# A change to a kernel

A Trainium2 kernel in raw Bass. Each change is traced through the code before it is run; then its result is given, and at the end why.

## The inputs

From the reference program:

~~~python
D_MODEL = 1024
BATCH = 1
SEQ = 256
DEPTH = 1
GRID_W = 64
CTX_LEN = 256
N_MIXERS = 2
M_HEADS = 4
M_DV = D_MODEL // M_HEADS
M_DK = M_DV // 2
M_CHUNK = 128
M_PROJ = 2 * M_HEADS * M_DK + 2 * M_HEADS * M_DV + 4 * M_HEADS
F_GROUPS = 8
F_GROUP_DIM = D_MODEL // F_GROUPS
FFN_DIM = 2816
CONV_W = 3
EPS = 1e-6
PLE_DIM = 256
MIX_WIDTH = D_MODEL
GDN_WIDTH = D_MODEL // 2
GDN_HEAD_DIM = 128
GDN_HEADS = GDN_WIDTH // GDN_HEAD_DIM
FOX_WIDTH = MIX_WIDTH - GDN_WIDTH
FOX_HEAD_DIM = 64
FOX_HEADS = FOX_WIDTH // FOX_HEAD_DIM
CONV_WIDTH = 4
CHUNK = 64
Q_BLOCK = 128
D_FF = -(-8 * D_MODEL // (3 * 256)) * 256
IN_SIZES = [3 * GDN_WIDTH, GDN_WIDTH, GDN_HEADS, GDN_HEADS, 3 * FOX_WIDTH, FOX_HEADS]
D_IN = sum(IN_SIZES)
IN_SPLITS = [sum(IN_SIZES[:i + 1]) for i in range(len(IN_SIZES) - 1)]
_drawn_inputs = setup_inputs
def setup_inputs(seed=0):
    out = dict(first_inputs(seed))
    for name, value in second_inputs(seed + 1).items():
        if name != "x":
            out[name + "_2"] = value
    return out
def setup_inputs(seed=0):
    import zlib
    import numpy as np
    out = dict(_drawn_inputs(seed))
    spreads = {}
    factors = {'ffn_conv_b': 6.832, 'ple_norm_w_2': 4.374}
    for name, (base, spread) in spreads.items():
        noise = np.random.default_rng([zlib.crc32(name.encode()), seed]).standard_normal(out[name].shape)
        drawn = base * np.exp(spread * noise) if base else spread * noise
        out[name] = __import__('jax').numpy.asarray(drawn.astype(out[name].dtype))
    for name, factor in factors.items():
        out[name] = (out[name] * factor).astype(out[name].dtype)
    return out
~~~

## The kernel

This version passes the check below. Parts that the changes do not touch are left out, as marked.

~~~python
from contextlib import ExitStack
import concourse.bass as bass
from concourse import mybir
F32 = mybir.dt.float32
F32R = mybir.dt.float32r
ALU = mybir.AluOpType
ACT = mybir.ActivationFunctionType
AX_X = mybir.AxisListType.X
P = 128
T = 256
TT = T // P
D = 1024
KD = D // P
NB = 512
# ... lines 15 to 17 left out
MH, DK, DV = 4, 128, 256
FF = 2816
KF = FF // P
# ... lines 21 to 26 left out
FOX_ORDER = (0, 2, 1, 3)
FH, FD = 8, 64
# ... lines 29 to 34 stand in the diff
    groups, split, at = [], [], {}
    def add(w, k0, nk, c0, ncol, consumer="split"):
        if consumer == "split":
            split.append(len(groups))
        groups.append((w[k0 * P:(k0 + nk) * P, c0:c0 + ncol].rearrange("(k p) n -> p k n", p=P), nk, ncol, consumer))
    def block(name, w, c0, nk=KD, ada_after=()):
# ... lines 41 to 77 left out
        tiles("gdn", w_in, 2 * j * P)
# ... lines 79 to 91 left out
    for n in range(2):
        block("down2", I["w_down_2"][0], n * NB, KF)
    at["ple_p"] = [len(split)]
    add(I["w_ple_proj_2"][0], 0, 2, 0, D)
# ... lines 96 to 109 stand in the diff
            if name not in sems:
# ... lines 111 to 128 stand in the diff
            before = 0
            for stage, n in FAMILY[kind]:
                if stage == name:
                    return before
                before += n
        def sb(scope, name, shape, dt=F32):
            return scope.enter_context(nc.sbuf_tensor(name, shape, dt))
        ps = ctx.enter_context(nc.psum_tensor("ps", [P, 8, NB], F32))
# ... lines 137 to 141 left out
        yg = full[:].rearrange("p k t -> p (k t)").rearrange("p (t n) -> p t n", t=TT)
        h_hi = sb(ctx, "h_hi", [P, KD, T], F32R)
        h_lo = sb(ctx, "h_lo", [P, KD, T], F32R)
        ident = sb(ctx, "ident", [P, P])
# ... lines 146 to 150 left out
        diag = sb(ctx, "diag", [P, 2 * TT, P])
# ... lines 152 to 155 left out
        for name, src in VEC:
# ... lines 157 to 161 left out
        def pcol(name, k):
            return cols[:, bass.ds(col[name] + k, 1)]
# ... lines 164 to 167 left out
        mod2 = sb(ctx, "mod2", [P, 2 * KD])
        mhalf = sb(ctx, "mhalf", [P, 16])
        ss = sb(ctx, "ss", [P, 64])
        rstd = sb(ctx, "rstd", [P, 64])
        junk = sb(ctx, "junk", [P, D])
        tmp = sb(ctx, "tmp", [P, 2, NB])
        with ExitStack() as b1:
            gp1 = sb(b1, "gp1", [P, D])
            gp2 = sb(b1, "gp2", [P, D])
# ... lines 177 to 208 left out
                bias = sb(mx, "bias", [P, 2, NB])
# ... lines 210 to 226 left out
                act_lo = sb(fs, "act_lo", [P, KF, T], F32R)
# ... lines 228 to 282 left out
            pgate = sb(b3, "pgate", [P, TT, D])
        raw_in = [S(f"raw_in{i}") for i in range(RING)]
        hi_ready, lo_ready, group_used = S("hi_ready"), S("lo_ready"), S("group_used")
# ... lines 286 to 302 left out
        def chained(eng, name):
            count = [0]
            def link(ins):
                count[0] += 1
                ins.then_inc(S(name), 1)
                eng.wait_ge(S(name), count[0])
# ... lines 309 to 316 left out
        def _(sp):
# ... lines 318 to 329 left out
            def loads(name, w, halves):
                def step(r, u):
# ... lines 332 to 335 left out
                    for half, c0 in enumerate(starts):
                        s, later = in_round(at[name][2 * u + half], r)
                        sp.wait_ge(lo_ready, s - RING + 1 + 2 * ROUND * later)
                        sp.dma_start(raw_view(split[s]), w[:, bass.ds(c0, 2 * P)].rearrange("(k p) n -> p k n", p=P))\
                            .then_inc(raw_in[split[s] % RING], 16)
                rounds(sp, step)
            first, last = split[at["up"][0]], split[at["up"][-1]]
# ... lines 343 to 345 left out
            loads("up", I["ffn_up_w"][0], (FF, 0))
            for g in range(last + 1, first2):
                load(g)
            loads("gate_up", I["w_gate_up_2"][0], (0, FF))
# ... lines 350 to 362 stand in the diff
            link = chained(pool, "pool_chain")
            def rms_scale(name, c0, n, width, halves=False, apart=TT):
                s = ss[:, c0:c0 + n]
                if halves:
                    link(pool.tensor_tensor(s, s, ss[:, c0 + apart:c0 + apart + n], ALU.add))
                link(pool.tensor_scalar(s, s, 1.0 / width, EPS, ALU.mult, ALU.add))
                pool.tensor_tensor(rstd[:, c0:c0 + n], s, mhalf[:, 0:n], ALU.pow).then_inc(S("rstd"), 1)
# ... lines 370 to 374 left out
            keep(ident[:], ALU.not_equal, [[-1, P]], 1, fill=1.0).then_inc(S("const_ready"), 1)
# ... lines 376 to 419 left out
            weighted_keys(2)
            weighted_keys(3)
# ... lines 422 to 439 stand in the diff
                pool.tensor_tensor(full[:, pair, :], h_hi[:, pair, :].bitcast(F32), h_lo[:, pair, :].bitcast(F32), ALU.add)\
                    .then_inc(S("full_ready"), 1)
            pool.wait_ge(S("x_upd"), 8)
# ... lines 443 to 450 left out
            pool.tensor_tensor(level[:, 0, :], level[:, 0, :], ident[:], ALU.subtract).then_inc(S("level_ready"), 1)
            for i in range(4):
# ... lines 453 to 456 left out
                pool.tensor_tensor(rstd[:, c], s, mhalf[:, 0:GH], ALU.pow).then_inc(S("rstd_l2"), 1)
# ... lines 458 to 485 left out
                    level_of(i + 1)
# ... lines 487 to 497 stand in the diff
        @block.scalar
        def _(act):
            s_next = [0]
            def hi_until(n):
                while s_next[0] < min(n, n_split):
                    s = s_next[0]
                    raw_arrived(act, split[s])
                    if s >= RING:
                        act.wait_ge(group_used, s - RING + 1)
                    act.copy(part_view(w_hi, s), raw_view(split[s])).then_inc(hi_ready, 1)
                    s_next[0] += 1
            def hi_ahead(s0, r, u):
                s, r = in_round(s0 + 2 * u, r)
                raw_arrived(act, split[s], r)
                act.wait_ge(group_used, s - RING + 1 + 2 * ROUND * r)
                act.copy(part_view(w_hi, s), raw_view(split[s])).then_inc(hi_ready, 1)
            def load(dst, src, sem_name):
                act.dma_start(dst, src).then_inc(S(sem_name), 16)
            n_sums = [0]
            def sum_sq(src, c):
# ... lines 518 to 544 stand in the diff
            act.wait_ge(S("vec_T"), 1)
            act.activation(cpad[:, :, 0:2], ps[:, 7, 0:2 * KD].rearrange("p (c k) -> p k c", c=2), ACT.Silu)\
                .then_inc(S("c_ready"), 1)
            load(ctx_tok, I["ctx"][0].rearrange("(t p) n -> p t n", p=P), "ctx_in")
# ... lines 549 to 557 left out
            for i in range(4):
                act.wait_ge(S("tr"), i + 1)
# ... lines 560 to 602 left out
            for h in range(MH):
                act.wait_ge(S("qk_T"), h + 1)
                bank = ps[:, 5 + h % 2, :]
# ... lines 606 to 645 left out
            hi_until(14)
            gate_o(0)
            gate_o(1)
# ... lines 649 to 660 stand in the diff
                j = ROUND * r + u
                act.wait_ge(group_used, U0 + 2 * j + 1)
                act.wait_ge(S("act_full"), j + 1)
                for f in range(2):
                    k = 2 * j + f
                    act.activation(cv[:, u, f, :], ps[:, 2 * u, f * T:(f + 1) * T], ACT.Identity,
                                   bias=pcol("conv_b", k), scale=pcol("conv_w", KF + k)).then_inc(S("conv_mid"), 1)
# ... lines 668 to 671 left out
                act.wait_ge(S("act_full"), ROUND + j + 1)
# ... lines 673 to 682 stand in the diff
            load(wsm[:, :, 8:16], I["w_in_2"][0][:, f0:f0 + FH].rearrange("(k p) n -> p k n", p=P), "small_in")
# ... lines 684 to 690 stand in the diff
                s = at["gdn"][j]
                hi_until(s + 3)
                act.wait_ge(group_used, s + 1)
                for f in range(2):
                    act.activation(r5[:, 2 * j + f, :], ps[:, j % 2, f * T:(f + 1) * T], ACT.Copy,
                                   scale=pcol("conv2", 36 + 2 * j + f)).then_inc(S("conv2_mid"), 1)
# ... lines 697 to 703 left out
            act.activation(sp2[:], sp2[:], ACT.Exp, scale=-1.0).then_inc(S("gate_exp"), 1)
# ... lines 705 to 708 left out
            def fsum_out(i):
                act.wait_ge(S("fsum_mm"), i + 1)
                act.activation(neg_c[:, 2 * i:2 * i + 2, :], ps[:, 7, :].rearrange("p (b t) -> p b t", b=2), ACT.Copy,
                               scale=-1.0).then_inc(S("neg_c_out"), 1)
# ... lines 713 to 823 left out
            def mix_hi(i):
                act.wait_ge(S("tr"), base("tr", "mix") + i + 1)
                k = 2 * MIX_PAIRS[i]
                dst, src = h_hi[:, k:k + 2, :], ps[:, 2 + i, :].rearrange("p (f t) -> p f t", f=2)
                if i < 2:
                    act.copy(dst, src).then_inc(S("hi"), 1)
                else:
                    act.activation(dst, src, ACT.Copy, scale=pcol("gdn_norm", 0)).then_inc(S("hi"), 1)
# ... lines 832 to 837 left out
            for t in range(TT):
                act.wait_ge(S("o_mm"), t + 1)
                for h in range(GH):
# ... lines 841 to 853 stand in the diff
                j = ROUND * r + u
                act.wait_ge(group_used, V0 + 2 * j + 1)
                act.wait_ge(S("act_full"), base("act_full", "gate_up") + j + 1)
# ... lines 857 to 860 left out
                act.wait_ge(S("act_full"), base("act_full", "gate_up") + ROUND + j + 1)
                act.copy(act2_hi[:, bass.ds(2 * j, 2), :], actf2[:, u]).then_inc(S("act_hi_ready"), 1)
            rounds(act, gate_up_step)
            s_next[0] = V0 + 2 * PAIRS + 3
# ... lines 865 to 877 stand in the diff
                    i = TT * n + t
                    if t == 0:
                        act.wait_ge(S("ple_mm"), n + 1)
                    else:
                        act.wait_ge(group_used, at["ple_g"][n] + 2)
# ... lines 883 to 889 stand in the diff
            s_next, a_next = [0], [0]
            def ada2_group():
                i = a_next[0]
                v, n, half = i // 4, i // 2 % 2, i % 2
# ... lines 894 to 906 left out
            def lo_until(n):
                while s_next[0] < min(n, n_split):
                    s = s_next[0]
                    while a_next[0] < len(ada2) and ada2[a_next[0]] < split[s]:
                        ada2_group()
                    dve.wait_ge(hi_ready, s + 1)
                    dve.tensor_tensor(part_view(w_lo, s), raw_view(split[s]), part_view(w_hi, s).bitcast(F32),
                                      ALU.subtract).then_inc(lo_ready, 1)
                    s_next[0] += 1
            def lo_ahead(s0, r, u):
                s, r = in_round(s0 + 2 * u, r)
                dve.wait_ge(hi_ready, s + 1 + 2 * ROUND * r)
                dve.tensor_tensor(part_view(w_lo, s), raw_view(split[s]), part_view(w_hi, s).bitcast(F32),
# ... lines 920 to 953 stand in the diff
                    dve.wait_ge(group_used, at[name][n] + nk)
                    c = slice(n * NB, (n + 1) * NB)
                    for t in range(TT):
                        dve.tensor_tensor(x[:, t, c], x[:, t, c], ps[:, 4 + 2 * n + t, :], ALU.add).then_inc(S("x_upd"), 1)
# ... lines 958 to 960 left out
            def first_diagonals(c):
                dve.wait_ge(S("rstd"), c + 1)
                for t in (TT * c, TT * c + 1):
                    dve.tensor_scalar(diag[:, t, :], ident[:], rstd[:, t:t + 1], None, ALU.mult).then_inc(S("diag"), 1)
# ... lines 965 to 968 left out
            for i in range(4):
                dve.wait_ge(S("tr"), 4 + i + 1)
# ... lines 971 to 982 left out
            gain = cols[:, col["pre_mix"]:col["pre_mix"] + KD].unsqueeze(2).to_broadcast([P, KD, 2])
# ... lines 984 to 986 left out
            for i, (lo, src, pair) in enumerate(first_pairs(h_lo, c_lo)):
# ... lines 988 to 995 left out
                if i:
                    lo, src, hi, pair = pending[i - 1]
                    dve.wait_ge(S("hi"), i)
                    lo_part(lo[:, pair, :], src[:, pair, :], hi[:, pair, :], "hT")
            lo, src, hi, pair = pending[-1]
# ... lines 1001 to 1108 left out
            def gated_head(h):
                dve.wait_ge(S("so_ready"), 4)
                dve.wait_ge(S("rstd"), base("rstd", "head") + h + 1)
                for t in range(TT):
                    c = slice(h * DV, (h + 1) * DV)
                    r = SS["head"] + TT * h + t
                    dve.scalar_tensor_tensor(ymix[:, t, c], hsum[:, t, c], rstd[:, r:r + 1], so[:, t, c], ALU.mult, ALU.mult)\
                        .then_inc(S("y1_ready"), 1)
# ... lines 1117 to 1127 left out
            link(dve.tensor_tensor(mod2[:], ps[:, 2, 0:2 * KD], bias2, ALU.add))
            dve.scalar_tensor_tensor(mod2[:, KD:], mod2[:, KD:], 1.0, cols[:, col["pre_ffn"]:col["pre_ffn"] + KD],
                                     ALU.add, ALU.mult).then_inc(S("mods_out"), 1)
            head_out(2)
# ... lines 1132 to 1147 stand in the diff
            dve.sem_inc(S("act_full"), ROUND)
            lo_until(U0 + 3)
            def up_step(r, u):
# ... lines 1151 to 1163 left out
                dve.wait_ge(group_used, U0 + 2 * j + 2)
# ... lines 1165 to 1168 left out
                lo_part(act_lo[:, pair, :], actf[:, u], act_hi[:, pair, :], "act_lo")
            rounds(dve, up_step)
            s_next[0] = U0 + 2 * PAIRS + 3
# ... lines 1172 to 1184 stand in the diff
                dve.wait_ge(S("conv2_mid"), 2 * j + 2)
                for f in (2 * j, 2 * j + 1):
# ... lines 1187 to 1306 left out
            A0 = at["att_out"][0]
# ... lines 1308 to 1325 left out
            def mix_lo(i):
# ... lines 1327 to 1331 left out
                else:
                    dve.scalar_tensor_tensor(h_lo[:, pair, :], src, pcol("gdn_norm", 0), h_hi[:, pair, :].bitcast(F32),
                                             ALU.mult, ALU.subtract).then_inc(S("hT"), 1)
# ... lines 1335 to 1340 left out
            for t in range(TT):
                dve.wait_ge(S("ss"), base("ss", "gdn") + GH * (t + 1))
                link(dve.tensor_tensor(og[:, t, :], ps[:, (0, 6)[t], :], zs[:, t, :], ALU.mult))
                dve.wait_ge(S("rstd"), base("rstd", "gdn") + t + 1)
                c = SS["gdn"] + GH * t
                dve.tensor_tensor(heads(mix[:, t, 0:GH * GD]), heads(og[:, t, :]), per_head(rstd[:, c:c + GH]), ALU.mult)\
# ... lines 1347 to 1362 stand in the diff
            def gate_up_step(r, u):
                j = ROUND * r + u
                lo_ahead(V0 + 3, r, u)
                dve.wait_ge(S("silu_ready"), PAIRS + j + 1)
                dve.wait_ge(group_used, V0 + 2 * j + 2)
# ... lines 1368 to 1374 left out
            dve.wait_ge(S("p_T"), 1)
            dve.tensor_copy(pT[:].rearrange("p k t -> p (k t)"), ps[:, 6, :]).then_inc(S("pT_ready"), 1)
# ... lines 1377 to 1385 stand in the diff
                for t in range(TT):
                    i = TT * n + t
                    c = slice(n * NB, (n + 1) * NB)
                    dve.wait_ge(S("sig_ready"), i + 1)
                    link(dve.tensor_tensor(pgate[:, t, c], pgate[:, t, c], tmp[:, i % 2, :], ALU.mult))
                    dve.tensor_tensor(x[:, t, c], x[:, t, c], pgate[:, t, c], ALU.add).then_inc(S("x_upd"), 1)
            dve.wait_ge(S("last_in"), 32)
            for t in range(TT):
                dve.wait_ge(S("rstd"), base("rstd", "final") + t + 1)
                dve.scalar_tensor_tensor(pgate[:, t, :], x[:, t, :], rstd[:, SS["final"] + t:SS["final"] + t + 1], gp3[:], ALU.mult, ALU.mult)\
                    .then_inc(S("result"), 1)
        @block.tensor
        def _(pe):
# ... lines 1399 to 1407 left out
            def weights(s):
                pe.wait_ge(lo_ready, s + 1)
                return part_view(w_hi, s), part_view(w_lo, s)
            def token_group(s, g0, nk, source, ready=None):
                a_hi, a_lo, t, bank = source
                hi, lo = part_view(w_hi, s), part_view(w_lo, s)
                tok = slice(t * P, (t + 1) * P)
                k0 = 4 * (s - g0)
                for i, k in enumerate(range(k0, min(k0 + 4, nk))):
                    if ready is not None:
                        ready(k, t)
# ... lines 1419 to 1427 stand in the diff
                            free(i)
                        ins = token_group(s, g0, nk, source, ready)
                        if done is not None and s == last and i < len(sources) - 1:
                            ins.then_inc(S(done), 1)
# ... lines 1432 to 1462 stand in the diff
                n = src.shape[0]
                return pe.transpose(dst, src, ident[0:n, 0:n])
            X0, X1 = (h_hi, h_lo, 0), (h_hi, h_lo, 1)
# ... lines 1466 to 1469 left out
            flip(ps[:, 7, 0:2 * KD], c_rows[:]).then_inc(S("vec_T"), 1)
            def ada1_group(i):
                n, half = i // 2, i % 2
# ... lines 1473 to 1487 left out
            def first_transposed(c, i):
                if c:
                    pe.wait_ge(S("x_out"), i + 1)
                for k in (2 * i, 2 * i + 1):
                    for t in range(TT):
                        if i == 0 and k == 0:
                            pe.wait_ge(S("diag"), TT * c + t + 1)
                        dst = ps[:, 2 + i, k % 2 * T + t * P:k % 2 * T + (t + 1) * P]
# ... lines 1496 to 1623 left out
            def outputs(h):
# ... lines 1625 to 1628 left out
                for d in range(2):
                    pr = prob[:, h, d, :]
                    for t in range(TT):
                        dst = ps[:, 4 + 2 * d + t, 0:DV + 1]
# ... lines 1633 to 1649 left out
            token_block(at["o"][0], [(*X0, 0), (*X1, 1)], free=lambda i: pe.wait_ge(S("v_done"), 4 + i + 1),
                        after_first=lambda: scores(3))
            out_states(0)
            mark("o1")
            token_block(at["o"][1], [(*X0, 2), (*X1, 3)], free=lambda i: pe.wait_ge(S("v_done"), 6 + i + 1),
                        after_first=lambda: out_states(2))
# ... lines 1656 to 1667 left out
            outputs(3)
# ... lines 1669 to 1693 stand in the diff
                pe.wait_ge(ada2_used, len(ada2))
# ... lines 1695 to 1709 stand in the diff
                for t in range(TT):
# ... lines 1711 to 1713 left out
                ins.then_inc(S("sgate_mm"), 1)
# ... lines 1715 to 1721 stand in the diff
                    ins = flip(ps[:, bank, h * GD:(h + 1) * GD], r5[:, 4 * i + h, t * P:(t + 1) * P])
# ... lines 1723 to 1733 left out
            def forget_sums(i):
# ... lines 1735 to 1738 left out
                for b in range(2):
                    f0, f1 = (lf2[:, t, 2 * i + b:2 * i + b + 1].to_broadcast([P, P]) for t in range(TT))
                    c = b * T
                    pe.matmul(ps[:, 7, c:c + P], f0, s_le_t[:], start=True, stop=True)
# ... lines 1743 to 1749 stand in the diff
                elif m == 2:
                    pe.wait_ge(S("fox_v_out"), TT)
# ... lines 1752 to 1758 stand in the diff
            gdn_tiles(1)
# ... lines 1760 to 1801 left out
            def by_token(name, t):
                g0 = at[name][0]
# ... lines 1804 to 1914 left out
            def mix_pair(i):
# ... lines 1916 to 1925 left out
                ins.then_inc(S("tr"), 1)
            def att_out(i, t):
                half, n = i // 2, i % 2
                k0 = 2 * MIX_PAIRS[2 * half]
                hi, lo = weights(at["att_out"][0] + i)
                tok = slice(t * P, (t + 1) * P)
                for kk in range(GH):
                    if n == 0 and t == 0 and kk % 2 == 0:
                        pe.wait_ge(S("hT"), base("hT", "mix") + 2 * half + kk // 2 + 1)
                    ins = mm3(ps[:, OUT_BANKS[n][t], :], (h_hi[:, k0 + kk, tok], h_lo[:, k0 + kk, tok]),
# ... lines 1936 to 1941 stand in the diff
            pe.wait_ge(S("u_out"), 1)
            for h in range(GH):
                hs = slice(h * GD, (h + 1) * GD)
# ... lines 1945 to 1964 left out
            att_out(0, 1)
            att_out(1, 0)
# ... lines 1967 to 1980 stand in the diff
            for k in range(2):
                for t in range(TT):
                    ins = flip(ps[:, 6, k * T + t * P:k * T + (t + 1) * P], p_tok[:, t, k * P:(k + 1) * P])
# ... lines 1984 to 1989 left out
            hi, lo = weights(s)
            for n in range(2):
                for t in range(TT):
                    for k in range(2):
                        tok, c = slice(t * P, (t + 1) * P), slice(n * NB, (n + 1) * NB)
                        ins = mm3(ps[:, 2 * n + t, :], (p_hi[:, k, tok], p_lo[:, k, tok]), (hi[:, k, c], lo[:, k, c]),
# ... lines 1996 to 2002 stand in the diff
                token_block(at["ple_g"][n], [(*X0, 2 * n), (*X1, 2 * n + 1)], ready=hT("norm5") if n == 0 else None,
                            done="ple_mm")
# ... lines 2005 to 2023 left out
~~~

## The check

Each version is built for the chip and then run in the instruction-level simulator with its race detector on. The run must end, and the outputs must be finite and agree with the reference within bounds. A version can fail by a data race, a semaphore race, a deadlock, NaN or inf, wrong values, a read of memory that it has not written, or a refusal by the build. The simulator fills memory that was never written with NaN and refuses most reads of bytes that still belong to an earlier tile. The race detector takes semaphore waits and drains, with what follows from them, as order. Queue order serves between TensorE's matmuls and transposes, except in the row-tile case below; on another engine it does not order a compute instruction's write after an earlier compute instruction's read, whatever the distance. It also counts as data races, when nothing orders them, two engines on one PSUM bank and 32-partition quadrant, reads included; two matmuls from different row tiles of one tiling mode into one bank and quadrant; and two Pool instructions in which different Q7 cores both read or both write the same 16 partitions, the cores being counted from each operand's start partition. A wait on an engine's compute instruction covers its earlier compute instructions. Most reads of SBUF or PSUM bytes last written under another tensor's name are refused, padding included.

## Change 1, to the kernel above

~~~diff
--- before.py
+++ after.py
@@ -29,6 +29,7 @@
 PLE = 256
 LEVELS = (2, 4, 8, 16, 32, 64)
 FOX_STEPS = ((1, None), (2, None), (3, 4), (5, 6), (7, 8), (9, None))
+NORM_BANKS = {"norm2": (0, 1, 6, 7), "norm3": (0, 1, 2, 3), "norm4": (0, 4, 5, 6), "norm5": (4, 5, 6, 7)}
 MIX_PAIRS = (2, 3, 0, 1)
 NEG = -1.0e30
 def plan_groups(I):
@@ -96,14 +97,11 @@
     for n in range(2):
         block("ple_g", I["w_ple_gate_2"][0], n * NB)
     return groups, split, at
-def two_blocks(nc, I, out, STOP=None):
+def two_blocks(nc, I, out):
     groups, split, at = plan_groups(I)
     ada1 = [g for g, x in enumerate(groups) if x[3] == "ada1"]
     ada2 = [g for g, x in enumerate(groups) if x[3] == "ada2"]
     n_split = len(split)
-    last_group = {"A": split[at["o"][1] + 1], "B": split[at["mix_out"][1] + 1], "D": split[at["down"][1] + 5],
-                  "E": split[at["att_out"][0] + 3], None: len(groups) - 1}[STOP]
-    n_split = sum(1 for g in split if g <= last_group)
     with ExitStack() as ctx:
         sems = {}
         def S(name):
@@ -111,18 +109,19 @@
                 sems[name] = ctx.enter_context(nc.semaphore(name))
             return sems[name]
         FAMILY = {
-            "ss": (("norm1", 4), ("head", 8), ("post1", 4), ("norm2", 4), ("post2", 4), ("norm3", 4), ("gdn", 8),
-                   ("norm4", 4), ("norm5", 4), ("final", 4)),
-            "rstd": (("norm1", 2), ("head", 4), ("post1", 1), ("norm2", 1), ("post2", 1), ("norm3", 1), ("gdn", 2),
-                     ("norm4", 1), ("norm5", 1), ("final", 2)),
+            "ss": (("norm1", 4), ("head", 8), ("post1", 8), ("post2", 8), ("gdn", 8), ("norm4", 4), ("norm5", 4),
+                   ("final", 4)),
+            "rstd": (("norm1", 2), ("head", 4), ("post1", 4), ("post2", 4), ("gdn", 2), ("norm4", 2), ("norm5", 2),
+                     ("final", 2)),
+            "t0_done": (("mix_out", 1), ("down", 1), ("att_out", 1)),
             "diag": (("norm1", 4), ("norm2", 2), ("norm3", 2), ("norm4", 2), ("norm5", 2)),
         }
         FAMILY["act_full"] = (("up", ROUND + PAIRS), ("gate_up", ROUND + PAIRS))
         for kind in ("conv_mid", "conv_done", "silu_ready", "act_hi_ready", "act_lo"):
             FAMILY[kind] = (("up", PAIRS), ("gate_up", PAIRS))
-        for kind in ("tr", "hi", "hT"):
-            FAMILY[kind] = tuple((name, KD // 2 if name == "mix" else KD)
-                                 for name in ("norm1", "y1", "norm2", "norm3", "mix", "norm4", "norm5"))
+        for kind, n in (("tr", KD // 2), ("hi", KD), ("hT", KD)):
+            FAMILY[kind] = (("norm1", KD), ("y1", n), ("norm2", n), ("norm3", n), ("mix", KD // 2), ("norm4", n),
+                            ("norm5", n))
         SS = {"norm1": 0, "head": 4, "post1": 12, "norm2": 16, "post2": 20, "norm3": 24, "l2": 28, "gdn": 44,
               "norm4": 52, "norm5": 56, "final": 60}
         def base(kind, name):
@@ -350,13 +349,8 @@
             for g in range(last2 + 1, len(groups)):
                 load(g)
             for t in range(TT):
-                if STOP:
-                    if STOP != "A":
-                        sp.wait_ge(S("x_upd"), {"B": 4, "D": 8, "E": 12}[STOP])
-                    sp.dma_start(out[0, t * P:(t + 1) * P, :], x[:, t, :]).then_inc(S("out_done"), 16)
-                else:
-                    sp.wait_ge(S("result"), t + 1)
-                    sp.dma_start(out[0, t * P:(t + 1) * P, :], pgate[:, t, :]).then_inc(S("out_done"), 16)
+                sp.wait_ge(S("result"), t + 1)
+                sp.dma_start(out[0, t * P:(t + 1) * P, :], pgate[:, t, :]).then_inc(S("out_done"), 16)
             sp.wait_ge(S("out_done"), 16 * TT)
         @block.gpsimd
         def _(pool):
@@ -422,18 +416,14 @@
             for h in range(MH):
                 pool.wait_ge(S("ss"), base("ss", "head") + TT * (h + 1))
                 rms_scale("head", SS["head"] + TT * h, TT, DV)
-            pool.wait_ge(S("ss"), base("ss", "post1") + 4)
-            rms_scale("post1", SS["post1"], TT, D, halves=True)
-            if STOP == "B":
-                return
-            pool.wait_ge(S("ss"), base("ss", "norm2") + 4)
-            rms_scale("norm2", SS["norm2"], TT, D, halves=True)
-            pool.wait_ge(S("ss"), base("ss", "post2") + 4)
-            rms_scale("post2", SS["post2"], TT, D, halves=True)
-            if STOP == "D":
-                return
-            pool.wait_ge(S("ss"), base("ss", "norm3") + 4)
-            rms_scale("norm3", SS["norm3"], TT, D, halves=True)
+            def post_norm(post, norm):
+                for t in range(TT):
+                    pool.wait_ge(S("ss"), base("ss", post) + 3 * (t + 1))
+                    rms_scale(post, SS[post] + t, 1, D, halves=True)
+                    pool.wait_ge(S("ss"), base("ss", post) + 3 * (t + 1) + 2)
+                    rms_scale(norm, SS[norm] + t, 1, D, halves=True)
+            post_norm("post1", "norm2")
+            post_norm("post2", "norm3")
             for i in range(4):
                 pair = slice(2 * i, 2 * i + 2)
                 pool.wait_ge(S("hT"), base("hT", "norm3") + 2 * i + 2)
@@ -487,11 +477,10 @@
             for t in range(TT):
                 pool.wait_ge(S("ss"), base("ss", "gdn") + GH * (t + 1))
                 rms_scale("gdn", SS["gdn"] + GH * t, GH, GD)
-            if STOP == "E":
-                return
-            for name in ("norm4", "norm5"):
-                pool.wait_ge(S("ss"), base("ss", name) + 4)
-                rms_scale(name, SS[name], TT, D, halves=True)
+            for name, counts in (("norm4", (2, 4)), ("norm5", (3, 4))):
+                for t in range(TT):
+                    pool.wait_ge(S("ss"), base("ss", name) + counts[t])
+                    rms_scale(name, SS[name] + t, 1, D, halves=True)
             for t in range(TT):
                 pool.wait_ge(S("ss"), base("ss", "final") + TT + t + 1)
                 rms_scale("final", SS["final"] + t, 1, D, halves=True)
@@ -518,27 +507,33 @@
                 n_sums[0] += 1
                 act.activation(junk[:, 0:src.shape[-1]], src, ACT.Square, accum_out=ss[:, c:c + 1]).then_inc(S("ss"), 1)
                 act.wait_ge(S("ss"), n_sums[0])
-            def norm(name, updates, by_token):
-                for i in range(4):
-                    t, n = (i // 2, i % 2) if by_token else (i % 2, i // 2)
-                    act.wait_ge(S("x_upd"), updates + i + 1)
-                    sum_sq(x[:, t, n * NB:(n + 1) * NB], SS[name] + TT * n + t)
-            def post(name, product):
+            def norm_half(name, updates, i, t, n):
+                act.wait_ge(S("x_upd"), updates + i + 1)
+                sum_sq(x[:, t, n * NB:(n + 1) * NB], SS[name] + TT * n + t)
+            def post_norm(post, norm, product, bank0, updates):
                 for n in range(2):
                     done = at[product][n] + at[product][1] - at[product][0]
-                    hi_until(done + 2)
-                    act.wait_ge(group_used, done)
+                    hi_until(done + 2 - n)
                     for t in range(TT):
-                        sum_sq(ps[:, 4 + 2 * n + t, :], SS[name] + TT * n + t)
-            def hi_T(name, bank0=0, scale=None, shift=None):
-                for k in range(KD):
-                    act.wait_ge(S("tr"), base("tr", name) + k + 1)
-                    src = ps[:, bank0 + k % 4, 0:T]
-                    if shift is None:
-                        ins = act.activation(h_hi[:, k, :], src, ACT.Copy, scale=scale(k))
-                    else:
-                        ins = act.activation(h_hi[:, k, :], src, ACT.Identity, scale=scale(k), bias=shift(k))
-                    ins.then_inc(S("hi"), 1)
+                        if n == 1 and t == 0:
+                            act.wait_ge(S("t0_done"), base("t0_done", product) + 1)
+                        else:
+                            act.wait_ge(group_used, done)
+                        sum_sq(ps[:, bank0 + 2 * n + t, :], SS[post] + TT * n + t)
+                        if n == 1:
+                            for half in range(2):
+                                norm_half(norm, updates, 2 * t + half, t, half)
+                hi_until(done + 2)
+            def hi_T(name, banks, scale, shift=None, pairs=range(KD // 2)):
+                for i in pairs:
+                    act.wait_ge(S("tr"), base("tr", name) + i + 1)
+                    for k in (2 * i, 2 * i + 1):
+                        src = ps[:, banks[i], k % 2 * T:(k % 2 + 1) * T]
+                        if shift is None:
+                            ins = act.activation(h_hi[:, k, :], src, ACT.Copy, scale=scale(k))
+                        else:
+                            ins = act.activation(h_hi[:, k, :], src, ACT.Identity, scale=scale(k), bias=shift(k))
+                        ins.then_inc(S("hi"), 1)
             load(c_rows[KD:, :], I["c_ctx"].rearrange("(k p) -> k p", p=P), "c_in")
             load(x[:], I["x"][0].rearrange("(t p) n -> p t n", p=P), "x_in")
             act.wait_ge(S("const_ready"), 1)
@@ -649,12 +644,9 @@
             hi_until(15)
             for h in range(MH):
                 head_squares(h)
-            hi_T("y1", scale=lambda k: pcol("m_norm", k))
-            post("post1", "mix_out")
-            if STOP == "B":
-                return
-            norm("norm2", 0, True)
-            hi_T("norm2", scale=lambda k: mod2[:, KD + k:KD + k + 1], shift=lambda k: mod2[:, k:k + 1])
+            hi_T("y1", (0, 1, 0, 1), lambda k: pcol("m_norm", k))
+            post_norm("post1", "norm2", "mix_out", 2, 0)
+            hi_T("norm2", NORM_BANKS["norm2"], scale=lambda k: mod2[:, KD + k:KD + k + 1], shift=lambda k: mod2[:, k:k + 1])
             U0 = at["up"][0]
             hi_until(U0 + 3)
             def up_step(r, u):
@@ -673,10 +665,7 @@
                 act.copy(act_hi[:, bass.ds(2 * j, 2), :], actf[:, u]).then_inc(S("act_hi_ready"), 1)
             rounds(act, up_step)
             s_next[0] = U0 + 2 * PAIRS + 3
-            post("post2", "down")
-            if STOP == "D":
-                return
-            norm("norm3", 4, True)
+            post_norm("post2", "norm3", "down", 4, 4)
             load(wsm[:, :, 0:8], I["w_in_2"][0][:, 4 * GH * GD:4 * GH * GD + 2 * GH].rearrange("(k p) n -> p k n", p=P),
                  "small_in")
             f0 = 4 * GH * GD + 2 * GH + 3 * FH * FD
@@ -684,7 +673,7 @@
             load(gprm[:, 0:4], I["dt_bias_2"][0].partition_broadcast(P), "small_in")
             load(gprm[:, 4:8], I["a_log_2"][0].partition_broadcast(P), "small_in")
             load(gprm[:, 8:16], I["fox_f_bias_2"][0].partition_broadcast(P), "small_in")
-            hi_T("norm3", scale=lambda k: pcol("attn_norm", k))
+            hi_T("norm3", NORM_BANKS["norm3"], lambda k: pcol("attn_norm", k))
             G0 = at["gdn"][0]
             hi_until(G0 + 3)
             def gdn_mid(j):
@@ -841,13 +830,13 @@
                     sum_sq(ps[:, (0, 6)[t], h * GD:(h + 1) * GD], SS["gdn"] + GH * t + h)
             mix_hi(2)
             mix_hi(3)
+            hi_until(at["att_out"][0] + 5)
+            for i in range(4):
+                norm_half("norm4", 8, i, i // 2, i % 2)
             hi_until(at["att_out"][0] + 6)
-            if STOP == "E":
-                return
-            norm("norm4", 8, False)
             load(p_tok[:], I["p_2"][0, 0].rearrange("(t p) n -> p t n", p=P), "last_in")
             load(gp3[:], I["final_norm_w_2"].partition_broadcast(P), "last_in")
-            hi_T("norm4", scale=lambda k: pcol("ffn_norm", k))
+            hi_T("norm4", NORM_BANKS["norm4"], lambda k: pcol("ffn_norm", k))
             V0 = at["gate_up"][0]
             hi_until(V0 + 3)
             def gate_up_step(r, u):
@@ -865,13 +854,14 @@
             act.wait_ge(S("pT_ready"), 1)
             act.copy(p_hi[:], pT[:]).then_inc(S("p_hi"), 1)
             hi_until(at["down2"][1] + 6 + 2)
-            norm("norm5", 12, False)
+            for i in range(4):
+                norm_half("norm5", 12, i, i % 2, i // 2)
             hi_until(at["ple_p"][0] + 3)
             act.wait_ge(group_used, at["ple_p"][0] + 1)
             for n in range(2):
                 for t in range(TT):
                     bank_out(pgate[:, t, n * NB:(n + 1) * NB], 2 * n + t, "p_out")
-            hi_T("norm5", 4, scale=lambda k: pcol("ple_norm", k))
+            hi_T("norm5", NORM_BANKS["norm5"], lambda k: pcol("ple_norm", k))
             for n in range(2):
                 hi_until(at["ple_g"][n] + 4)
                 for t in range(TT):
@@ -883,7 +873,8 @@
                     if i >= 2:
                         act.wait_ge(S("x_upd"), 16 + i - 1)
                     bank_out(tmp[:, i % 2, :], i, "sig_ready", ACT.Sigmoid)
-            norm("final", 16, False)
+            for i in range(4):
+                norm_half("final", 16, i, i % 2, i // 2)
         @block.vector
         def _(dve):
             link = chained(dve, "dve_chain")
@@ -920,34 +911,36 @@
                                   ALU.subtract).then_inc(lo_ready, 1)
             def lo_part(lo, src, hi, want):
                 dve.tensor_tensor(lo, src, hi.bitcast(F32), ALU.subtract).then_inc(S(want), 1)
-            def transposed(name, scale, shift=None, bank0=0):
+            def transposed(name, banks, scale, shift=None):
                 for k in range(KD):
                     dve.wait_ge(S("hi"), base("hi", name) + k + 1)
-                    src, hi = ps[:, bank0 + k % 4, 0:T], h_hi[:, k, :].bitcast(F32)
+                    src, hi = ps[:, banks[k // 2], k % 2 * T:(k % 2 + 1) * T], h_hi[:, k, :].bitcast(F32)
                     if shift:
                         link(dve.tensor_scalar(full[:, k, :], src, scale(k), shift(k), ALU.mult, ALU.add))
                         ins = dve.tensor_tensor(h_lo[:, k, :], full[:, k, :], hi, ALU.subtract)
                     else:
                         ins = dve.scalar_tensor_tensor(h_lo[:, k, :], src, scale(k), hi, ALU.mult, ALU.subtract)
                     ins.then_inc(S("hT"), 1)
-            def diagonal(name):
-                dve.wait_ge(S("rstd"), base("rstd", name) + 1)
-                for t in range(TT):
-                    c = SS[name] + t
-                    dve.tensor_scalar(diag[:, t, :], ident[:], rstd[:, c:c + 1], None, ALU.mult).then_inc(S("diag"), 1)
-            def post_residual(name, gain):
-                for n in range(2):
-                    for t in range(TT):
-                        dve.wait_ge(S("ss"), base("ss", name) + TT * n + t + 1)
-                        c = slice(n * NB, (n + 1) * NB)
-                        link(dve.tensor_tensor(yg[:, t, c], ps[:, 4 + 2 * n + t, :], gain[:, c], ALU.mult))
-                dve.wait_ge(S("rstd"), base("rstd", name) + 1)
-                for t in range(TT):
+            def diagonal(name, t, count):
+                dve.wait_ge(S("rstd"), count)
+                c = SS[name] + t
+                dve.tensor_scalar(diag[:, t, :], ident[:], rstd[:, c:c + 1], None, ALU.mult).then_inc(S("diag"), 1)
+            def post_norm(post, norm, gain, bank0):
+                def gained(n, t, count):
+                    dve.wait_ge(S("ss"), base("ss", post) + count)
+                    c = slice(n * NB, (n + 1) * NB)
+                    link(dve.tensor_tensor(yg[:, t, c], ps[:, bank0 + 2 * n + t, :], gain[:, c], ALU.mult))
+                gained(0, 0, 1)
+                gained(0, 1, 2)
+                for t in range(TT):
+                    gained(1, t, 3 * (t + 1))
+                    dve.wait_ge(S("rstd"), base("rstd", post) + 2 * t + 1)
                     for n in range(2):
                         c = slice(n * NB, (n + 1) * NB)
-                        r = SS[name] + t
+                        r = SS[post] + t
                         dve.scalar_tensor_tensor(x[:, t, c], yg[:, t, c], rstd[:, r:r + 1], x[:, t, c], ALU.mult, ALU.add)\
                             .then_inc(S("x_upd"), 1)
+                    diagonal(norm, t, base("rstd", post) + 2 * t + 2)
             def residual(name, nk):
                 for n in range(2):
                     lo_until(at[name][n] + nk + 2)
@@ -1132,16 +1125,13 @@
             lo_until(15)
             gated_head(0)
             gated_head(1)
+            gated_head(2)
             head_out(3)
-            gated_head(2)
             gated_head(3)
-            transposed("y1", lambda k: pcol("m_norm", k))
-            lo_until(at["mix_out"][1] + 4)
-            post_residual("post1", gp1)
-            if STOP == "B":
-                return
-            diagonal("norm2")
-            transposed("norm2", lambda k: mod2[:, KD + k:KD + k + 1], lambda k: mod2[:, k:k + 1])
+            transposed("y1", (0, 1, 0, 1), lambda k: pcol("m_norm", k))
+            lo_until(at["mix_out"][1] + 3)
+            post_norm("post1", "norm2", gp1, 2)
+            transposed("norm2", NORM_BANKS["norm2"], lambda k: mod2[:, KD + k:KD + k + 1], lambda k: mod2[:, k:k + 1])
             def up_half(u):
                 return ps[:, 2 * u + 1, :].rearrange("p (f t) -> p f t", f=2)
             U0 = at["up"][0]
@@ -1172,13 +1162,9 @@
             lo_until(at["down"][1] + 2)
             dve.wait_ge(S("ada_sum"), 3)
             times_gate(0, gp2)
-            lo_until(at["down"][1] + 6)
-            post_residual("post2", gp2)
-            if STOP == "D":
-                return
             lo_until(at["down"][1] + 6 + 1)
-            diagonal("norm3")
-            transposed("norm3", lambda k: pcol("attn_norm", k))
+            post_norm("post2", "norm3", gp2, 4)
+            transposed("norm3", NORM_BANKS["norm3"], lambda k: pcol("attn_norm", k))
             G0 = at["gdn"][0]
             def gdn(j):
                 lo_until(at["gdn"][j] + 3)
@@ -1347,16 +1333,18 @@
                     .then_inc(S("mix_ready"), 1)
             mix_lo(2)
             mix_lo(3)
-            for n in range(2):
-                lo_until(A0 + 5 + n)
-                dve.wait_ge(group_used, A0 + 3 + n)
-                c = slice(n * NB, (n + 1) * NB)
-                for t in range(TT):
+            lo_until(A0 + 5)
+            for t in range(TT):
+                if t == 0:
+                    dve.wait_ge(S("t0_done"), base("t0_done", "att_out") + 1)
+                else:
+                    dve.wait_ge(group_used, A0 + 4)
+                for n in range(2):
+                    c = slice(n * NB, (n + 1) * NB)
                     dve.tensor_tensor(x[:, t, c], x[:, t, c], ps[:, OUT_BANKS[n][t], :], ALU.add).then_inc(S("x_upd"), 1)
-            if STOP == "E":
-                return
-            diagonal("norm4")
-            transposed("norm4", lambda k: pcol("ffn_norm", k))
+            for t in range(TT):
+                diagonal("norm4", t, base("rstd", "norm4") + t + 1)
+            transposed("norm4", NORM_BANKS["norm4"], lambda k: pcol("ffn_norm", k))
             V0 = at["gate_up"][0]
             dve.sem_inc(S("act_full"), ROUND)
             lo_until(V0 + 3)
@@ -1377,9 +1365,9 @@
             dve.wait_ge(S("p_hi"), 1)
             lo_part(p_lo[:], pT[:], p_hi[:], "p_lo")
             residual("down2", 6)
-            lo_until(at["ple_p"][0] + 3)
-            diagonal("norm5")
-            transposed("norm5", lambda k: pcol("ple_norm", k), bank0=4)
+            for t in range(TT):
+                diagonal("norm5", t, base("rstd", "norm5") + t + 1)
+            transposed("norm5", NORM_BANKS["norm5"], lambda k: pcol("ple_norm", k))
             lo_until(n_split)
             dve.wait_ge(S("p_out"), 4)
             for n in range(2):
@@ -1419,9 +1407,10 @@
                     ins = mm3(ps[:, bank, :], (a_hi[:, k, tok], a_lo[:, k, tok]), (hi[:, i, :], lo[:, i, :]),
                               k == 0, k == nk - 1)
                 return ins
-            def token_block(g0, sources, nk=KD, after_first=None, ready=None, free=None, done=None):
+            def token_block(g0, sources, nk=KD, after_first=None, ready=None, free=None, done=None, tail=None):
                 last = g0 + (nk + 3) // 4 - 1
-                for s in range(g0, last + 1):
+                together = range(g0, last - 1 if tail else last + 1)
+                for s in together:
                     weights(s)
                     for i, source in enumerate(sources):
                         if free is not None and s == g0:
@@ -1432,31 +1421,37 @@
                     ins.then_inc(group_used, 1)
                     if after_first is not None and s == g0:
                         after_first()
-            def feature_tiles(s, bank, r=0):
+                if tail:
+                    for i, source in enumerate(sources):
+                        for s in (last - 1, last):
+                            weights(s)
+                            ins = token_group(s, g0, nk, source, ready)
+                            if i == len(sources) - 1:
+                                ins.then_inc(group_used, 1)
+                            elif s == last:
+                                ins.then_inc(S("t0_done"), 1)
+            def feature_tiles(s, bank, r=0, ready=None):
                 s, r = in_round(s, r)
                 pe.wait_ge(lo_ready, s + 1 + 2 * ROUND * r)
                 hi, lo = part_view(w_hi, s), part_view(w_lo, s)
                 for f in range(2):
                     fs_ = slice(f * P, (f + 1) * P)
                     for k in range(KD):
+                        if ready is not None and f == 0:
+                            ready(k)
                         ins = mm3(ps[:, bank, f * T:(f + 1) * T], (hi[:, k, fs_], lo[:, k, fs_]),
                                   (h_hi[:, k, :], h_lo[:, k, :]), k == 0, k == KD - 1)
                 ins.then_inc(group_used, 1)
-            def transposed(name, src, by_diag, bank0=0, ready=None):
-                for k in range(KD):
-                    if k >= 4:
-                        pe.wait_ge(S("hT"), base("hT", name) + k - 3)
-                    if ready is not None:
-                        ready(k)
-                    for t in range(TT):
-                        if by_diag and k == 0:
-                            pe.wait_ge(S("diag"), base("diag", name) + t + 1)
-                        dst = ps[:, bank0 + k % 4, t * P:(t + 1) * P]
-                        if by_diag:
-                            ins = pe.matmul(dst, src[:, t, k * P:(k + 1) * P], diag[:, t, :], start=True, stop=True)
-                        else:
-                            ins = pe.transpose(dst, src[:, t, k * P:(k + 1) * P], ident[:])
-                    ins.then_inc(S("tr"), 1)
+            def transposed(name):
+                for t in range(TT):
+                    pe.wait_ge(S("diag"), base("diag", name) + t + 1)
+                    for k in range(KD):
+                        dst = ps[:, NORM_BANKS[name][k // 2], k % 2 * T + t * P:k % 2 * T + (t + 1) * P]
+                        ins = pe.matmul(dst, x[:, t, k * P:(k + 1) * P], diag[:, t, :], start=True, stop=True)
+                        if t == TT - 1 and k % 2:
+                            ins.then_inc(S("tr"), 1)
+            def pair_of(name):
+                return lambda k: pe.wait_ge(S("hT"), base("hT", name) + max(k + 1, 2))
             def hT(name):
                 return lambda k, t: pe.wait_ge(S("hT"), base("hT", name) + k + 1) if t == 0 else None
             def flip(dst, src):
@@ -1669,25 +1664,33 @@
             mark("gv+out23")
             pe.wait_ge(S("o_done"), 4)
             pe.wait_ge(S("mods_out"), 3)
-            transposed("y1", ymix, False, ready=lambda k: pe.wait_ge(S("y1_ready"), TT * (k // 2 + 1)))
+            def y_pair(h):
+                pe.wait_ge(S("y1_ready"), TT * (h + 1))
+                if h >= 2:
+                    pe.wait_ge(S("hT"), base("hT", "y1") + 2 * (h - 1))
+                for f in range(2):
+                    for t in range(TT):
+                        k = 2 * h + f
+                        ins = flip(ps[:, h % 2, f * T + t * P:f * T + (t + 1) * P], ymix[:, t, k * P:(k + 1) * P])
+                ins.then_inc(S("tr"), 1)
+            for h in range(MH - 1):
+                y_pair(h)
+            token_block(at["mix_out"][0], [(*X0, 2), (*X1, 3)], ready=hT("y1"), after_first=lambda: y_pair(MH - 1))
             mark("mix_out")
             pe.wait_ge(S("h_sum"), 2 * MH)
-            for n in range(2):
-                token_block(at["mix_out"][n], [(*X0, 4 + 2 * n), (*X1, 5 + 2 * n)], ready=hT("y1") if n == 0 else None)
-            if STOP == "B":
-                return
+            token_block(at["mix_out"][1], [(*X0, 4), (*X1, 5)], tail="t0_done")
             def ffn(name, norm):
-                pe.wait_ge(S("hT"), base("hT", norm) + KD)
                 def step(r, u):
                     pe.wait_ge(S("act_full"), base("act_full", name) + ROUND * r + u + 1)
                     for half in range(2):
-                        feature_tiles(at[name][2 * u + half], 2 * u + half, r)
+                        feature_tiles(at[name][2 * u + half], 2 * u + half, r, pair_of(norm) if u == half == 0 else None)
                 rounds(pe, step)
             def second(name, first, hi, lo, before_last=None):
                 pe.wait_ge(S("act_full"), base("act_full", first) + PAIRS + ROUND - 2)
                 for n in range(2):
                     token_block(at[name][n], [(hi, lo, 0, 4 + 2 * n), (hi, lo, 1, 5 + 2 * n)], nk=KF,
-                                ready=lambda k, t: pe.wait_ge(S("act_lo"), base("act_lo", first) + k // 2 + 1) if not n and not t else None)
+                                ready=lambda k, t: pe.wait_ge(S("act_lo"), base("act_lo", first) + k // 2 + 1) if not n and not t else None,
+                                tail="t0_done" if n and name == "down" else None)
                     if n == 0 and before_last is not None:
                         before_last()
             def gate2():
@@ -1695,15 +1698,13 @@
                 pe.wait_ge(S("act_full"), ROUND + PAIRS)
                 gate_vector(3, 0)
             mark("norm2")
-            transposed("norm2", x, True)
+            transposed("norm2")
             mark("up")
             ffn("up", "norm2")
             mark("down")
             second("down", "up", act_hi, act_lo, gate2)
-            if STOP == "D":
-                return
             mark("norm3")
-            transposed("norm3", x, True)
+            transposed("norm3")
             def small_gates():
                 pe.wait_ge(S("full_ready"), 4)
                 pe.wait_ge(S("small_in"), 16 * 7)
@@ -1715,7 +1716,7 @@
             def gdn_tiles(j):
                 if j >= 2:
                     pe.wait_ge(S("conv2_done"), 2 * (j - 1))
-                feature_tiles(at["gdn"][j], j % 2)
+                feature_tiles(at["gdn"][j], j % 2, ready=pair_of("norm3") if j == 0 else None)
             def to_tokens(i, t, bank):
                 pe.wait_ge(S("conv2_silu"), 4 * i + 4)
                 for h in range(GH):
@@ -1743,7 +1744,6 @@
                     pe.matmul(ps[:, 7, c + P:c + T], f0, ones[:], start=True, stop=False)
                     ins = pe.matmul(ps[:, 7, c + P:c + T], f1, s_le_t[:], start=False, stop=True)
                 ins.then_inc(S("fsum_mm"), 1)
-            pe.wait_ge(S("hT"), base("hT", "norm3") + 4)
             def fox_tiles(m):
                 if m < 2:
                     pe.wait_ge(S("conv2_done"), 8 + 2 * (m + 1))
@@ -1752,7 +1752,6 @@
                 else:
                     pe.wait_ge(S("fox_T"), 2 * m)
                 feature_tiles(at["fox"][m], m if m < 2 else 3)
-            pe.wait_ge(S("hT"), base("hT", "norm3") + KD)
             mark("gdn")
             gdn_tiles(0)
             small_gates()
@@ -1936,6 +1935,8 @@
                               (hi[:, kk, :], lo[:, kk, :]), half == 0 and kk == 0, half == 1 and kk == GH - 1)
                 if t == TT - 1:
                     ins.then_inc(group_used, 1)
+                elif i == 3:
+                    ins.then_inc(S("t0_done"), 1)
             mix_pair(0)
             mix_pair(1)
             pe.wait_ge(S("k_dec_ready"), 1)
@@ -1967,14 +1968,11 @@
             mix_pair(2)
             mix_pair(3)
             att_out(1, 1)
-            for i in (2, 3):
-                for t in range(TT):
-                    att_out(i, t)
-            if STOP == "E":
-                return
-            pe.wait_ge(S("x_upd"), 12)
+            for t in range(TT):
+                att_out(2, t)
+                att_out(3, t)
             mark("norm4")
-            transposed("norm4", x, True)
+            transposed("norm4")
             mark("gate_up")
             ffn("gate_up", "norm4")
             pe.wait_ge(S("last_in"), 32)
@@ -1996,7 +1994,7 @@
                                   k == 0, k == 1)
             ins.then_inc(group_used, 1)
             pe.wait_ge(S("x_upd"), 16)
-            transposed("norm5", x, True, bank0=4)
+            transposed("norm5")
             mark("norm5")
             pe.wait_ge(S("p_out"), 4)
             for n in range(2):
~~~

### Trace

1. The hunks, in order.
- `NORM_BANKS` gives each norm four PSUM banks. `STOP` is removed throughout.
- `FAMILY`: ss and rstd fold norm2 and norm3 into post1 and post2. `t0_done` is new. tr counts pairs after norm1; hi and hT stay per k in y1 and norm2 to norm5.
- sp: output always from pgate.
- Pool: `post_norm` and the norm4/norm5 scales run per token tile.
- Act: `norm_half`, `post_norm`, and `hi_T`, which reads two k out of one bank.
- Dve: `transposed` reads two k per bank, `diagonal` is per t, `post_norm` replaces `post_residual`, and `gated_head(2)` moves ahead of `head_out(3)`.
- Pe: `token_block` gains a tail, `feature_tiles` a ready hook, `transposed` uses one bank per pair, `y_pair` is new, mix_out moves to banks 2 to 5, and att_out runs by t. The waits for all of hT before ffn and gdn are replaced by `pair_of`.

2. Post-norm counts. Act on ss, from base: n=0 gives 1 and 2; n=1, t=0 gives 3, then norm halves 4 and 5; t=1 gives 6, then 7 and 8. Pool waits `3 * (t + 1)` = 3, 6 and `+ 2` = 5, 8. The rstd order is post t0, norm t0, post t1, norm t1 = 1 to 4; dve waits `2 * t + 1` and `2 * t + 2`. Eight ss and four rstd match FAMILY. The columns `SS[post] + t` and that plus TT are the two halves of one token tile. Counts agree.

3. Can the post-norm loop lock? Act's norm halves need x_upd `updates + i + 1`, with i = 2t + half. Dve updates x by t, then n, the same order. Dve's `gained(1, 1, 6)` follows `diagonal(norm, 0)`, which needs rstd 2, hence ss 5, hence x_upd 2, which dve has already issued. Act then waits `group_used` for t=1, which the tail raises without waiting on dve's norm. No cycle.

4. The tail. For mix_out n=1 there are two groups, so `together` is empty; source 0 takes both and raises `t0_done`, then source 1 raises group_used twice. For source 0's bank, act waits t0_done and reads bank 4 while Pe writes bank 5: different banks. The family gives mix_out, down and att_out one t0_done each; att_out raises it at i=3, t=0. For the ring, act asks for one group fewer at n=1 (`done + 2 - n`). RING's value is left out, but Pe's source 1 waits on nothing of act's beyond weights already needed by source 0, so the tail itself closes no cycle.

5. Does `y_pair(3)`, delayed behind the first mix_out group, lock dve? Pe needs lo_ready for that group while dve may already sit in `transposed("y1", ...)`, waiting for pair 3. Dve ran `lo_until(15)` before that, and act `hi_until(15)`. The start of mix_out in the split numbering is in left-out lines, so this is not fully decidable here; the constants 14 and 15 fit a start at 12 (four qk, four v and four o groups), where groups 12 to 14 are ready. No lock is shown.

6. Pe against readers in y1. `y_pair(2)` rewrites bank 0 after hT y1 2, `y_pair(3)` bank 1 after 4. Dve's hT for k=1 means its own reads of that pair ended, and act's hi came before it. Pe is ordered.

7. Act against dve in the paired banks. Before the change, k used bank `bank0 + k % 4`, so act at k=1 and dve at k=0 were in different banks. Now `hi_T("y1", (0, 1, 0, 1), ...)` runs, for i=0:
- wait tr +1; k=0: `src = ps[:, banks[i], k % 2 * T:...]` is bank 0, columns 0 to 255, then `then_inc(S("hi"), 1)`;
- k=1: bank 0, columns 256 to 511, with no wait between the two activations.
Dve in `transposed`, k=0: `dve.wait_ge(S("hi"), base("hi", name) + k + 1)`, that is +1, met as soon as act's k=0 read ends. Its source `ps[:, banks[k // 2], ...]` is bank 0, columns 0 to 255, read as an input of `scalar_tensor_tensor`.

Is dve's k=0 read ordered with act's k=1 read? Dve knows act only up to hi +1. Act's k=1 waits for nothing from dve. Neither precedes the other, and both cover bank 0 on all 128 partitions. The Trainium skill's page on PSUM states that ScalarE and VectorE on one bank and quadrant collide even when both read and the columns are disjoint. Could dve be held elsewhere? Its instructions before `transposed("y1")` are `gated_head(3)` and its waits on rstd, so "head", which trail act's head squares, not hi. Nothing supplies the order.

8. Other trips. Middle, k=4 (i=2, bank 0 again): dve waits hi +5, act reads k=5 in bank 0 unordered. Last, k=6: dve waits +7, act's k=7 sits in bank 1 likewise. For odd k dve waits for both of act's reads, so only even k is exposed. Act's next pair lies in another bank. The printed conv code differs: `dve.wait_ge(S("conv2_mid"), 2 * j + 2)` waits for both halves of a bank before dve reads.

9. The same pattern follows in norm2, norm3, norm4 and norm5. In norm2 with shift, dve's `tensor_scalar(full[:, k, :], src, ...)` at k=0 reads bank 0 while act may read k=1 there.

10. `pair_of` waits `max(k + 1, 2)`: Pe's first feature tile writes bank 0 only after hT 2, when dve has left bank 0; by k=7 all eight are in, before bank 1 is written. That covers Pe against dve, and act's reads precede those hT.

11. Norm4: the removed `x_upd` 12 wait is replaced by diag, issued by dve after all four x updates. Pool's counts (2, 4) follow act's order t, n. Norm5 sums run n, t, so t=0 is complete at 3: (3, 4). OUT_BANKS is left out. Yg shares `full`; dve's later writes of `full` for norm2 come after hi, which follows tr and diag and so its yg reads.

12. Weighing. Counts, the tail and the bank reuse by Pe hold as far as printed lines show. The pair-per-bank layout leaves dve's even-k read and act's odd-k read of one bank unordered, on every schedule, first at y1 in bank 0. The unseen mix_out numbering could only matter as a lock and appears consistent. The forecast is a PSUM bank conflict between ScalarE and VectorE, reported as a data race.

Verdict before the run: it fails with a data race (chance of passing: 4 in 100).

### Result

The version failed with a data race.

~~~text
PsumBankConflict: PSUM bank conflict (core 0): DVE READ(ps) and the earlier Activation READ(ps) both use PSUM bank 0, partitions 0-31, and nothing orders them: the earlier instruction is Activation instruction #101 and engine DVE is only synchronized with Activation instructions through #100.
Prior Instruction I-956 : ACT Activation out=[dt.float32r@h_hi_set+256:[[2048, 128], [1, 256]]] in=[dt.float32@ps_set+256:[[4096, 128], [1, 256]], 0, dt.float32@cols_set+89:[[233, 128], [1, 1]], 0] func=ActivationFunctionType.Copy  update:S[hi]++1
Current Instruction I-2259 : DVE TensorScalarPtr wait:S[hi]>=9 out=[dt.float32r@h_lo_set:[[2048, 128], [1, 256]]] in=[dt.float32@ps_set:[[4096, 128], [1, 256]], dt.float32@cols_set+88:[[233, 128], [1, 1]], dt.float32@h_hi_set:[[2048, 128], [1, 256]]] op0=AluOpType.mult reverse0=False op1=AluOpType.subtract reverse1=False apply_transpose=False is_tensor_scalar_addr=False is_scalar_tensor_tensor=True is_tensor_tensor_scan=False negate_second_output=False  update:S[hT]++1
~~~

## Trying a fix

Step 7 found this fault. The ScalarE read at `ps_set+256` is y1's k=1 in bank 0; VectorE reads `ps_set`, k=0, after `S[hi]>=9`, synchronized only through #100, not #101. Waiting for the pair's second `hi` orders them, covering every norm in step 9.

~~~diff
--- before.py
+++ after.py
@@ -914,5 +914,5 @@
             def transposed(name, banks, scale, shift=None):
                 for k in range(KD):
-                    dve.wait_ge(S("hi"), base("hi", name) + k + 1)
+                    dve.wait_ge(S("hi"), base("hi", name) + 2 * (k // 2) + 2)
                     src, hi = ps[:, banks[k // 2], k % 2 * T:(k % 2 + 1) * T], h_hi[:, k, :].bitcast(F32)
                     if shift:
~~~

For k = 0, 2, 4, 6 the wait becomes base plus 2, 4, 6, 8, so both ScalarE reads of a bank end before VectorE's first. ScalarE waits for nothing of VectorE's between two halves of a pair, so no cycle forms, and no count passes KD. The remaining risk is a later fault hidden by this one, in the tails or in banks whose earlier users are left out. Chance of passing: 85 in 100.

The patched version passed the check.

The pass confirms that the longer wait closes the reported conflict and that no other fault stops the simulator's run; the patched version was not run on a chip. It cures the fault. It gives up only the overlap of VectorE's even-k read with ScalarE's odd-k read, which was the fault; odd k waits as before. No run tested the further norms alone.

## Why change 1 failed

The deciding rule is that two engines on one PSUM bank and quadrant, with nothing that orders them, conflict even when both only read, and disjoint columns do not help. It stands in the check's text and in the Trainium skill's page on PSUM. Before the change, `bank0 + k % 4` gave neighbouring k different banks, so the shorter wait was enough. By that page, reads that overlap in time on a chip end in error 1004 and mostly wrong data.

The trace in hindsight. Step 7 decided it, and the message names the pair of reads that it found. Step 8 rightly limits the exposure to even k.

Step 9's further norms follow from the same code, though no message names them. The one changed wait serves all five calls of VectorE's `transposed`, so the patched version has this fault in none of them.

Step 5 rested on a guess, a mix_out start at 12, from left-out lines. Step 4 left RING open and step 11 left OUT_BANKS open. The later pass shows no lock and no bank conflict there in the simulator, which settles these doubts for the patched version there only.

To carry over. When a change packs two tiles into one PSUM bank, check that each access a second engine makes to that bank is ordered, before or after, with every access the first engine makes to the same bank and quadrant, reads included, and not just with those to the columns it consumes.
